# A change to a kernel

A Trainium2 kernel in Tile. Each change is traced through the code before it is run; then its result is given, and at the end why.

## The inputs

From the reference program:

~~~python
D_MODEL = 1024
BATCH = 1
SEQ = 512
DEPTH = 1
GRID_W = 64
CTX_LEN = 256
N_DIR = 2
GDN_HEADS = 8
GDN_DK = 128
GDN_DV = 128
GDN_CHUNK = 64
CONV_K = 3
HGRN_HEADS = 8
HGRN_DK = 128
HGRN_DV = 128
HGRN_CHUNK = 64
D_FF = 4 * D_MODEL
EPS = 1e-6
QKV_W = GDN_HEADS * (2 * GDN_DK + GDN_DV)
IN_WIDTHS = (
    QKV_W,
    GDN_HEADS * GDN_DV,
    N_DIR * GDN_HEADS,
    N_DIR * GDN_HEADS,
    N_DIR * HGRN_HEADS * HGRN_DK,
    HGRN_HEADS * HGRN_DK,
    HGRN_HEADS * HGRN_DV,
    HGRN_HEADS * HGRN_DV,
    2 * D_MODEL,
)
IN_TOTAL = sum(IN_WIDTHS)
kernel_name = "hybrid_gdn_hgrn2_dit_block"
_drawn_inputs = setup_inputs
def setup_inputs(seed: int = 0) -> dict:
    key = jax.random.key(seed)
    ks = jax.random.split(key, 20)
    f32 = jnp.float32
    def nrm(k, shape, scale):
        return scale * jax.random.normal(k, shape, f32)
    dt = jnp.exp(jax.random.uniform(ks[10], (DEPTH, N_DIR, GDN_HEADS), f32,
                                    float(np.log(1e-3)), float(np.log(1e-1))))
    return {
        "x": nrm(ks[0], (BATCH, SEQ, D_MODEL), 1.0),
        "c": nrm(ks[1], (BATCH, D_MODEL), 1.0),
        "ctx": nrm(ks[2], (BATCH, CTX_LEN, D_MODEL), 1.0),
        "c_ctx": nrm(ks[3], (D_MODEL,), 1.0),
        "w_ada": nrm(ks[4], (DEPTH, D_MODEL, 6 * D_MODEL), 0.5 * D_MODEL ** -0.5),
        "b_ada": nrm(ks[5], (DEPTH, 6 * D_MODEL), 0.02),
        "norm_g": 1.0 + nrm(ks[6], (DEPTH, 4, D_MODEL), 0.02),
        "w_in": nrm(ks[7], (DEPTH, D_MODEL, IN_TOTAL), D_MODEL ** -0.5),
        "conv_w": nrm(ks[8], (DEPTH, CONV_K, CONV_K, QKV_W), 1.0 / CONV_K),
        "gdn_a_log": jnp.log(jax.random.uniform(ks[9], (DEPTH, N_DIR, GDN_HEADS), f32, 1.0, 16.0)),
        "gdn_dt_bias": dt + jnp.log(-jnp.expm1(-dt)),
        "gdn_norm_w": 1.0 + nrm(ks[11], (DEPTH, GDN_DV), 0.02),
        "hgrn_lb_logits": nrm(ks[12], (DEPTH + 1, N_DIR, HGRN_HEADS * HGRN_DK), 0.5),
        "hgrn_norm_w": 1.0 + nrm(ks[13], (DEPTH, HGRN_DV), 0.02),
        "w_branch_a": nrm(ks[14], (DEPTH, GDN_HEADS * GDN_DV, D_MODEL), (GDN_HEADS * GDN_DV) ** -0.5),
        "w_branch_b": nrm(ks[15], (DEPTH, HGRN_HEADS * HGRN_DV, D_MODEL), (HGRN_HEADS * HGRN_DV) ** -0.5),
        "w_out": nrm(ks[16], (DEPTH, D_MODEL, D_MODEL), D_MODEL ** -0.5),
        "w_mlp_in": nrm(ks[17], (DEPTH, D_MODEL, D_FF), D_MODEL ** -0.5),
        "w_mlp_out": nrm(ks[18], (DEPTH, D_FF, D_MODEL), D_FF ** -0.5),
    }
def setup_inputs(seed=0):
    import zlib
    import numpy as np
    out = dict(_drawn_inputs(seed))
    spreads = {}
    factors = {'ctx': 3.489,
     'c_ctx': 5.464,
     'norm_g': 4.098,
     'gdn_norm_w': 8.0,
     'hgrn_lb_logits': 6.091,
     'hgrn_norm_w': 8.0}
    for name, (base, spread) in spreads.items():
        noise = np.random.default_rng([zlib.crc32(name.encode()), seed]).standard_normal(out[name].shape)
        drawn = base * np.exp(spread * noise) if base else spread * noise
        out[name] = jnp.asarray(drawn.astype(out[name].dtype))
    for name, factor in factors.items():
        out[name] = (out[name] * factor).astype(out[name].dtype)
    return out
~~~

## The kernel

This version passes the check below. Parts that the changes do not touch are left out, as marked.

~~~python
from contextlib import ExitStack
from heapq import heappop, heappush
from itertools import cycle
import numpy as np
import concourse.bacc as bacc
import concourse.bass as bass
import concourse.tile as tile
from concourse import mybir
from concourse.bass_utils import run_bass_kernel_spmd
F32 = mybir.dt.float32
F32R = mybir.dt.float32r
BF16 = mybir.dt.bfloat16
# ... lines 13 to 16 left out
PSUM = bass.MemoryType.PSUM
DRAM = bass.MemoryType.DRAM
P = 128
NK = 8
TL, TC = 512, 256
T = TL + TC
NB, NBL = 6, 4
NH = 8
# ... lines 25 to 37 stand in the diff
TOP = 1200
NRAW = 2
NSPLIT = 4
def uses():
    ada = [("ada", s, j) for s in range(12) for j in range(4)]
    names, late = ada[:16], ada[16:]
    for i, n in enumerate(ORDER_DENSE + [(w, c) for w in ("wb", "wa") for c in range(NK)]):
        names.append(n)
        if late and i >= ADA_FROM + ADA_STEP * (32 - len(late)):
            names.append(late.pop(0))
    names += [("wo", k) for k in range(NK)]
    names += [("m1", c) for c in range(NSPLIT)] * 2 + [("m1", c) for c in range(NSPLIT, 16)]
    names += [("m2", 0, ch, p) for ch in range(2) for p in range(8)]
    names += [("m1", c) for c in range(16, 32)]
    names += [("m2", 1, ch, p) for ch in range(2) for p in range(8)]
    return names
def ada_tiles(s):
    return [2 * s, 2 * s + 1, 8 + 2 * s, 9 + 2 * s] if s < 4 else list(range(4 * s, 4 * s + 4))
PIECES = {n: i for i, n in enumerate(dict.fromkeys(uses()))}
def colpiece(w, c0):
    return w[:, c0 : c0 + P].reshape(NK, P, P).transpose(1, 0, 2).reshape(P, NK * P)
def pack_weights(d):
    w_in, ada = d["w_in"][0], d["w_ada"][0]
    out = np.empty((len(PIECES), P, NK * P), np.float32)
    offs = {"k": OK_, "q": OQ, "v": OV, "ga": OGA, "f0": OF, "f1": OF + 1024, "qb": OQB, "ib": OI, "gb": OGB, "mg": OMG}
# ... lines 63 to 93 left out
def pack_consts():
# ... lines 95 to 118 left out
    for l, w in enumerate(LEVELS):
# ... lines 120 to 122 left out
    s = np.zeros((64, 34), np.float32)
    s[:32, :32] = np.eye(32)
    s[32:, :32] = np.eye(32)
    s[0, 32] = s[2, 32] = s[1, 33] = s[3, 33] = 1.0
    return s
# ... lines 128 to 138 stand in the diff
    @staticmethod
# ... lines 140 to 145 stand in the diff
        for c in x.shape[1:]:
            n *= c
        return n
    @staticmethod
    def packets(x):
        n, run = 1, 1
        dims = list(x.ap)
        for s, c in dims:
            n *= c
        for s, c in reversed(dims if bass.MemoryType.DRAM in str(x.space) else dims[1:]):
# ... lines 156 to 159 left out
    def cost(self, e, op, o, ins, kw, start):
        n = max([self.free(x) for x in [o] + ins[:1]])
        ps = any(bass.MemoryType.PSUM in str(x.space) for x in [o] + ins)
        if e == "pe":
            if op == "transpose":
                return 0.11
# ... lines 166 to 183 stand in the diff
            return op != "memset"
        if any(bass.MemoryType.PSUM in str(x.space) for x in [o] + ins):
            return False
        return op in ("tensor_copy", "tensor_scalar", "tensor_tensor", "scalar_tensor_tensor")
    def note(self, e, op, a, kw):
        aps = [x for x in list(a) + list(kw.values()) if hasattr(x, "tensor") and hasattr(x, "ap")]
        o, ins = aps[0], aps[1:]
        t = [x for x in a if x in TABLES]
# ... lines 192 to 198 stand in the diff
            self.t["dma"] = max(start + 1.0, self.t["dma"]) + (r * 9 + by * 0.037) / 14000
            fin = self.t["dma"] + 1.4
        else:
            c = self.cost(e, op, o, ins, kw, start)
            if e == "pe":
# ... lines 204 to 206 left out
                    c *= 1.8
            fin = start + c
            if e in self.lock and self.shared(e, op, o, ins):
                q = self.lock["pool" if e == "dve" else "dve"]
                if q > start:
# ... lines 212 to 221 stand in the diff
        self.real, self.name, self.clock, self.engine = real, name, clock, real.engine
    def __getattr__(self, op):
        f = getattr(self.real, op)
        def call(*a, **kw):
            r = f(*a, **kw)
            if self.clock.on:
                self.clock.note(self.name, op, a, kw)
            return r
        return call
def block(ctx: ExitStack, tc, xT, ctxT, x, wp, wab, vec, consts, small, alog, dtb, out, dbg=None):
    nc = tc.nc
    clk = Clock()
    pe, act, dve, pool, sp = (Engine(e, n, clk) for e, n in ((nc.tensor, "pe"), (nc.scalar, "act"), (nc.vector, "dve"), (nc.gpsimd, "pool"), (nc.sync, "sp")))
    dbg = dbg or {}
    cp = ctx.enter_context(tc.tile_pool(name="cp", bufs=1))
    wpool = ctx.enter_context(tc.tile_pool(name="wpool", bufs=2))
    ps = ctx.enter_context(tc.tile_pool(name="ps", bufs=1, space=PSUM))
# ... lines 239 to 246 stand in the diff
    def lb(name):
        return bank(next(lbs), 1, name)
    def gb(name):
        return bank("g", 1, name)
    def dump(name, t):
# ... lines 252 to 254 left out
    with tc.high_priority(offset=3 * TOP):
# ... lines 256 to 261 left out
    ones = cp.tile([P, P], F32, name="ones")
    dve.memset(ones, 1.0)
    colw = cp.tile([P, 1], F32, name="colw")
    dve.memset(colw, 1.0 / P)
    colr = cp.tile([P, 1], F32R, name="colr")
    act.copy(colr, colw)
    epst = cp.tile([P, 1], F32, name="epst")
    dve.memset(epst, EPS)
    hp = ctx.enter_context(tc.tile_pool(name="hp", bufs=1, side="right", reuse_waits="tile"))
# ... lines 271 to 279 left out
    wh = hctx.enter_context(tc.tile_pool(name="wh", bufs=1, side="right", reuse_waits="tile"))
    wk = wctx.enter_context(tc.tile_pool(name="wk", bufs=1, reuse_waits="tile"))
    def stage(name, shape=(P, T)):
        return wk.tile(list(shape), F32, tag="st", bufs=2, name=name)
    xs = []
    with tc.high_priority(offset=3 * TOP):
# ... lines 286 to 304 left out
    def cut(eng=dve):
        if loaded and (p2s or loaded[0][0] not in RES):
            n, raw = loaded.pop(0)
            if n in RES:
                hi, lo = (p2s[0].tile([P, NK * P], F32R, tag=f"u{2 * n[1] + i - 4}", bufs=1, name="wres") for i in range(2))
            elif n in ORDER_DENSE[2:4]:
                hi, lo = (q.tile([P, NK * P], F32R, tag=t, bufs=2 if t == "qBF" else 1, name=t) for q, t in (((wk, "pA"), (wk, "alo")) if n == ORDER_DENSE[2] else ((wh, "qBF"), (wh, "hk"))))
            else:
                hi = wpool.tile([P, NK * P], F32R, tag="whi", bufs=2, name="whi")
                lo = wpool.tile([P, NK * P], F32R, tag="wlo", bufs=2, name="wlo")
# ... lines 315 to 319 left out
    def weights(n, ahead=True):
# ... lines 321 to 325 left out
        m, hi, lo = ready.pop(0)
# ... lines 327 to 330 left out
    def split(x, hi, lo, eng=None):
        act.copy(hi, x)
        (eng or dve).tensor_tensor(lo, x, hi.bitcast(F32), ALU.subtract)
    def mm3g(out, wh, wl, xh, xl, c0, c1, start=True, stop=True, nk=NK):
# ... lines 335 to 346 left out
    with tc.high_priority(offset=3 * TOP):
# ... lines 348 to 364 left out
    sq2 = wh.tile([P, 2, T], F32, tag="hk", bufs=1, name="sq")
# ... lines 366 to 385 left out
    def scale(k):
        (dve if k in XDVE else pool).tensor_tensor(xs[k], xs[k], rstd, ALU.mult)
    def modulate(s):
        row = lb("adarow")
        for k in range(NK):
# ... lines 391 to 394 left out
            else:
                hi = wk.tile([P, 512], F32R, tag=(t := next(his)), bufs=2 if t[0] == "X" else 1, name="ahi")
                act.copy(hi, raw)
                p, t = next(los)
                lo = p.tile([P, 512], F32R, tag=t, bufs=2 if t == "hA" else 1, name="alo")
                dve.tensor_tensor(lo, raw, hi.bitcast(F32), ALU.subtract)
                pe.matmul(row[:4, :], cst[:, k, :], hi, start=k == 0, stop=False)
                pe.matmul(row[:4, :], cst[:, k, :], lo, start=False, stop=k == NK - 1)
            yield
        with tc.high_priority(offset=TOP):
            rs = stage("rs")[:4, :512]
            act.copy(rs, row[:4, :])
        yield
        with tc.high_priority(offset=TOP):
            ada_end(s, rs, row)
            k2 = slice(2 * s, 2 * s + 2)
            dve.tensor_scalar(gsc[:, k2, :], mod[:, 8 + 2 * s : 10 + 2 * s, :], 1.0, None, ALU.add)
            dve.tensor_tensor(gsc[:, k2, :], gsc[:, k2, :], percol(vt[:, V_NORM + 2 * s : V_NORM + 2 * s + 2], 2), ALU.mult)
        for k in range(2 * s, 2 * s + 2):
            full = wk.tile([P, T], F32, tag=f"d{k % 2}", bufs=1, name="full")
            with tc.high_priority(offset=HPRI):
                for j, c0, c1 in ((0, 0, TL), (1, TL, T)):
                    act.activation(hh[k][:, c0:c1], xs[k][:, c0:c1], AF.Identity, bias=mod[:, k, j : j + 1], scale=gsc[:, k, j : j + 1])
                    (dve if k in FDVE else pool).tensor_scalar(full[:, c0:c1], xs[k][:, c0:c1], gsc[:, k, j : j + 1], mod[:, k, j : j + 1], ALU.mult, ALU.add)
                dve.tensor_tensor(hl[k], full, hh[k].bitcast(F32), ALU.subtract)
    finished, blocked, heap, seq = {}, [], [], [0]
    def push(at, prio, gen):
        seq[0] += 1
        heappush(heap, (at, prio, seq[0], gen))
# ... lines 424 to 441 stand in the diff
        a = max(clk.t["dve"], clk.now, clk.lock["pool"]) + 0.17 + n / 960
        b = max(clk.t["pool"], clk.now, clk.lock["dve"]) + 0.12 + n * 0.00225
        return dve if ps or a < b + FAVOUR * (0.12 + n * 0.00225) else pool
    N96 = [P, NB, 16]
    ab = cp.tile([P, 32], F32, name="ab")
# ... lines 447 to 449 left out
    def strengths():
# ... lines 451 to 459 left out
        act.copy(wabs[:, :, 0:32], wab3)
        act.activation(ab[:, 0:16], ab[:, 0:16], AF.Exp)
        dve.tensor_tensor(wabs[:, :, 32:64], wab3, wabs.bitcast(F32)[:, :, 0:32], ALU.subtract)
# ... lines 463 to 522 left out
        act.copy(rows_[:, 0, :], pgr[:96, :P])
# ... lines 524 to 533 left out
    def load_grow(t, h, d, nb, e):
        sp.dma_start(t[:, :nb, :].rearrange("p n c -> p (n c)"), AP(grow.tensor, grow.offset + (e * 16 + d * 8 + h) * NB * P, [[0, P], [1, nb * P]]))
    NZ = 2
    zp = [wk.tile([P, 10, 66], F32, tag=f"zp{i}", bufs=1, name=f"zp{i}") for i in range(NZ)]
    zc = [wk.tile([P, 258], F32, name=f"zc{i}") for i in range(NZ)]
# ... lines 539 to 547 stand in the diff
            act.copy(zc[i][:, 1:257], b[:, :TC])
    def conv_stream():
        for c in range(24):
            yield [("copied", c)] + ([("ctail", c - 2)] if c > 1 else [])
            t, both, ti, dst, dst_t = convs[c]
            i = c % NZ
            w = vt[:, V_CONV + ti * 9 : V_CONV + ti * 9 + 9]
            acc = wk.tile([P, T], F32, tag="acc", bufs=2, name="acc")
            a3 = acc[:, :TL].rearrange("p (r c) -> p r c", r=8)
            for t in range(9):
                src = zp[i][:, t // 3 : t // 3 + 8, t % 3 : t % 3 + 64]
                if t == 0:
                    act.activation(a3, src, AF.Copy, scale=w[:, 0:1])
                    if both:
                        act.activation(acc[:, TL:], zc[i][:, 0:256], AF.Copy, scale=w[:, 3:4])
                    yield there(acc)
                    continue
                dve.scalar_tensor_tensor(a3, src, w[:, t : t + 1], a3, ALU.mult, ALU.add)
                yield "dve"
            if both:
                for t in range(1, 3):
                    src = zc[i][:, t : t + 256]
                    dve.scalar_tensor_tensor(acc[:, TL:], src, w[:, 3 + t : 4 + t], acc[:, TL:], ALU.mult, ALU.add)
                    yield "dve"
            tails.append(acc)
            finish(("taps", c))
    def conv_tails():
        for c in range(24):
            yield [("taps", c)]
            name, both, ti, dst, dst_t = convs[c]
            acc = tails[c]
            n = T if both else TL
            sg = wk.tile([P, T], F32, tag="sg", bufs=1, name="sg")
            act.activation(sg[:, :n], acc[:, :n], AF.Sigmoid)
            yield
            either(n).tensor_tensor(acc[:, :n], acc[:, :n], sg[:, :n], ALU.mult)
            yield
            if dst is not None:
                sp.dma_start(dst, acc[:, :n])
            if dst_t is not None:
                tr = wk.tile([P, T], F32, tag="sg", bufs=1, name="tr")
                dve.transpose(tr, acc)
                yield there(tr)
                to_rows(tr, dst_t)
            finish(("ctail", c))
            finish(name)
# ... lines 594 to 605 left out
    ms_d = dr.tile([16, TL], F32, name="ms_d")
# ... lines 607 to 656 left out
    def solve(bt):
# ... lines 658 to 666 left out
            t_ = wk.tile([96, 2, j, n], F32, tag="pT", bufs=1, name="pT")
# ... lines 668 to 676 left out
    def levels(h):
        wc16 = wk.tile([P, NB, 16], F32, tag="wc", bufs=1, name="wc")
        sp.dma_start(wc16, AP(W_d.tensor, W_d.offset + h * NB * P * 16, [[16, P], [P * 16, NB], [1, 16]]))
        X = [wk.tile([P, NB, P], F32, tag=f"{'X' if h % 3 < 2 else 'd'}{d}", bufs=2 if h % 3 < 2 else 1, name=f"X{d}") for d in range(2)]
        for n0 in (0, 3):
# ... lines 682 to 740 left out
            act.copy(V64[32:64, :, 0:32], nt[32:64])
            act.copy(V64[64:96, :, 32:64], nt[64:96])
            yield there(V64, O64)
            y = mmu(O64, V64, 64, "y64")
            act.copy(U64[32:64, :, 0:32], n_[0:32])
            act.copy(U64[64:96, :, 32:64], n_[96:128])
            act.copy(Xf[0:32, :, 32:64], n_[32:64])
            act.copy(Xf[64:96, :, 96:128], n_[96:128])
            act.copy(Xb[32:64, :, 0:32], n_[0:32])
            act.copy(Xb[96:128, :, 64:96], n_[64:96])
            yield there(y)
            act.copy(yz[0:64, :, 64:128], y[0:64])
            act.copy(yz[64:128, :, 0:64], y[64:128])
            yield there(yz, U64)
            n_ = mmu(yz, U64, 64, "n64")
            yield there(n_)
            act.copy(Xf[0:64, :, 64:128], n_[0:64])
            act.copy(Xb[64:128, :, 0:64], n_[64:128])
            yield
# ... lines 760 to 783 stand in the diff
        yield [("cut", i)]
        m, hi, lo = ready.pop(0)
        assert m == n, (m, n)
        return i, hi, lo
    def used(i):
        finish(("used", i), max(clk.t["pe"], clk.now))
    def loader():
        i = nload[0]
        while queue:
            if i >= NRAW:
                yield [("raw", i - NRAW)]
            load()
            finish(("loaded", i))
            i += 1
            yield 0.0
    def cutter():
        i, n = ncut[0], npre
        his = [0, 1]
        while loaded or queue:
            yield [("loaded", i)]
            name, raw = loaded[0]
            if name in RES:
# ... lines 806 to 813 stand in the diff
                if len(his) > 1:
                    yield [("used", his[-2])]
                loaded.pop(0)
                hi = wpool.tile([P, NK * P], F32R, tag="whi", bufs=2, name="whi")
                act.copy(hi, raw)
                yield
                lo = wpool.tile([P, NK * P], F32R, tag="wlo", bufs=2, name="wlo")
                either(1024).tensor_tensor(lo, raw, hi.bitcast(F32), ALU.subtract)
                ready.append((name, hi, lo))
                finish(("raw", i))
                his.append(n)
                finish(("cut", n))
                n += 1
            i += 1
    CONV, TWO = {"q": 0, "k": 8, "v": 16}, ("f0", "f1", "k", "v", "ib")
# ... lines 829 to 832 left out
    def product(name, n=None):
        kind, h = name
        two = kind in TWO
        if kind in CONV:
            dst = {"q": (q_d[h], None), "k": (kT_d[h], kt_d[h]), "v": (None, vt_d[h])}[kind]
            c = len(convs)
            convs.append((name, two, CONV[kind] + h, *dst))
            def first(a):
# ... lines 841 to 854 stand in the diff
        def gates(p, c):
            if kind == "ib":
                act.copy(st[0][:, c], p)
                return
            act.activation(st[0][:, c], p, AF.Sigmoid)
            act.activation(st[1][:, c], p, AF.Sigmoid, scale=-1.0)
        def first(a):
            st.extend(stage(kind) for _ in range(1 + two))
# ... lines 863 to 868 left out
            if kind == "mg":
                yield
            elif kind == "qb":
# ... lines 872 to 874 left out
            else:
                yield there(s)
                w = V_GW if kind == "ga" else V_HW
                dve.scalar_tensor_tensor(s, a, vt[:, w : w + 1], s, ALU.mult, ALU.mult)
                yield there(s)
            sp.dma_start({"qb": qb_d, "ga": gs_d, "gb": gs_d, "mg": mg_d}[kind][h + 8 * (kind == "gb")], s)
            finish(name)
        def second(b):
# ... lines 883 to 885 left out
            if kind == "ib":
# ... lines 887 to 889 left out
                finish(name)
# ... lines 891 to 893 left out
            finish(name)
        return first, second
    def dense(n):
        i, hi, lo = yield from piece(n)
        na, a = yield from dbank("pl")
        outs = None
# ... lines 900 to 911 stand in the diff
        hi, lo = weights(n, False)
        a, b = mk("pl"), None
        g = [mm3g(a, hi, lo, hh, hl, 0, TL)]
        if kind in TWO:
            b = mk("pc")
            g.append(mm3g(b[:, :TC], hi, lo, hh, hl, TL, T))
# ... lines 918 to 939 stand in the diff
        if not GB:
            GB.append(bank("g", 1, "gg"))
        gg = GB[0][:, 256 * i : 256 * i + 256]
        def ob(name):
            return bank("ol"[i], 1, name)
# ... lines 945 to 948 left out
        if i:
            two = [[x[:, k, :] for k in range(2)] for x in (wk.tile([P, 2, TL], F32, tag=t, bufs=1, name=t) for t in ("pA", "alo"))]
        else:
            two = [[wk.tile([P, TL], F32, tag=f"{t}{d}", bufs=1, name=t) for d in range(2)] for t in ("at", "qg")]
        attn, qg = [[x.rearrange("p (n c) -> p n c", n=NBL) for x in y] for y in two]
# ... lines 954 to 957 left out
        for d in range(2):
            sp.dma_start(attn[d], D_d[h, d])
            load_grow(qg[d], h, d, NBL, 1)
        yield there(vs)
        for n in range(NB):
            act.activation(vs[:, n, :], vs[:, n, :], AF.Copy, scale=skn[:, h, n : n + 1])
        yield there(vs, kt, kT)
        X = Xs[h]
# ... lines 966 to 977 left out
        for st in range(NB):
            at = [((4, 5, 0, 1, 2, 3), (5, 4, 3, 2, 1, 0))[d][st] for d in range(2)]
# ... lines 980 to 998 left out
            for v, tag, sc in ((vk, "vk", sK), (vn, "R", sD)):
                for d, n in enumerate(at):
                    if st >= 2 if v is vn else st < NB - 1:
                        t = wk.tile([P, P], F32, tag=f"{tag}{i}{d}", bufs=1, name=tag)
                        act.activation(t, gg[:, d * P : d * P + P], AF.Copy, scale=sc[:, h, d, n : n + 1])
                        v.append(t)
            if st >= 2:
                if o is None:
                    yield [("mix", h)]
                    o = ob("og")
                for d, n in enumerate(at):
# ... lines 1010 to 1012 left out
            if st < NB - 1:
                for d, n in enumerate(at):
                    pe.matmul(gg[:, d * P : d * P + P], kt[:, n * P : n * P + P], vk[d], start=True, stop=True)
            if st >= 2:
                for d, n in enumerate(at):
                    todo -= 1
                    pe.matmul(o[:, n * P : n * P + P], vn[d], attn[d][:, n, :], start=False, stop=todo == 0)
            if st < NB - 1:
                yield there(gg)
                for d, n in enumerate(at):
                    if st:
                        dve.scalar_tensor_tensor(S[d], S[d], dto[:, n, col[d]], gg[:, d * P : d * P + P], ALU.mult, ALU.add)
                    else:
                        S[d] = wk.tile([P, P], F32, tag=f"S{i}{d}", bufs=1, name="S")
                        act.copy(S[d], gg[:, d * P : d * P + P])
# ... lines 1028 to 1037 stand in the diff
            act.copy(t, o)
            dump(f"oa{h}", t)
        finish(("gdn", h))
    Hs = {}
    def la_(name):
        return bank("ha", 1, name)
    def sb_(name):
        return bank("hb", 1, name)
    def hgrn(h):
        kFB = wh.tile([P, 2, T], F32, tag="kFB", bufs=1, name="kFB")
        T1 = wh.tile([P, 2, T], F32, tag="T1", bufs=1, name="T1")
        q = wh.tile([P, TL], F32, tag="qh", bufs=1, name="qh")
# ... lines 1050 to 1055 left out
        for d in range(2):
            act.activation(T1[:, d, :], T1[:, d, :], AF.Identity, bias=lbt[:, d * 8 + h : d * 8 + h + 1], scale=olb[:, d * 8 + h : d * 8 + h + 1])
        yield there(kFB)
        for d in range(2):
            act.activation(kFB[:, d, :], kFB[:, d, :], AF.Copy, scale=olb[:, d * 8 + h : d * 8 + h + 1])
# ... lines 1061 to 1117 left out
    def states(h):
# ... lines 1119 to 1131 left out
        for d, n in enumerate((0, 3)):
            pe.matmul(p0[:, (2 + d) * P : (3 + d) * P], kt[d][:, n, :], v[:, n, :], start=False, stop=d == 1)
        yield
        for d in range(2):
            act.copy(S[d][0], p0[:, d * P : d * P + P])
# ... lines 1137 to 1139 left out
        p1 = sb_("hS1")
        for st in (1, 2):
            for d, n in enumerate((st, 3 - st)):
# ... lines 1143 to 1147 left out
        o = sb_("oh")
        for n in range(NBL):
            pe.matmul(o[:, n * P : n * P + P], v[:, n, :], A[:, n, :], start=n == 0, stop=False)
        for st in range(NBL):
            for d, n in enumerate((st, 3 - st)):
                ns = slice(n * P, n * P + P)
                pe.matmul(o[:, ns], S[d][st], qBF[:, 1 - d, ns], start=False, stop=st == NBL - 1 and d == 1)
        yield
# ... lines 1156 to 1162 stand in the diff
            dump(f"ob{h}", t)
        finish(("hgrn", h))
    def start():
        mks = (dn, hb, lambda n: bank("g", 1, n), lambda n: bank("o", 1, n))
        sets = [modulate(s) for s in range(4)]
        with tc.high_priority(offset=2 * TOP):
            squares()
        for k in range(NK):
            next(sets[0])
# ... lines 1172 to 1175 left out
        next(sets[0])
        scale(0)
        scale(1)
        cut()
        cut()
        four = [dense_first(t, mk) for t, mk in zip(ORDER_DENSE, mks)]
        for s in range(1, 4):
            todo = 8 if s > 1 else 0
            for k in range(NK):
                if k == LAG[s] and s > 1:
                    next(sets[s - 1])
                if k == LAG[s] + 1:
                    next(sets[s - 1], None)
                    scale(2 * s)
                    scale(2 * s + 1)
                next(sets[s])
                if todo and k >= GAP[s]:
                    next(four[-todo % 4])
                    todo -= 1
            for _ in range(todo):
                next(four[-todo % 4])
                todo -= 1
        next(sets[3])
        for k in range(8):
            if k == LAST:
                next(sets[3], None)
            next(four[k % 4])
        return four
    def dense_stream(four):
        npiece[0] = len(four)
        for i, (t, g) in enumerate(zip(ORDER_DENSE, four)):
            while True:
                try:
                    next(g)
                except StopIteration as e:
                    a, b = e.value
                    break
                yield "pe"
# ... lines 1214 to 1222 stand in the diff
            yield from ada_flush()
        for w, nrm in (("wb", 1), ("wa", 0)):
            yield [("norm", nrm)]
            if nrm:
                m0.extend(parts(hp, [("h0", 3), ("h1", 3)], F32, "m0") + [wk.tile([P, TL], F32, tag=f"X{i}", bufs=2, name="m0") for i in range(2)])
            else:
                m = parts(hp, [(f"h{i}", 3) for i in range(2, 8)], F32R, "m")
                mh.extend(m[:NK])
                ml.extend(m[NK : 2 * NK])
            yh, yl = ys[nrm]
            for c in range(NK):
                i, hi, lo = yield from piece((w, c))
                g = wk.tile([P, TL], F32, tag=next(gtags), bufs=1, name="gt")
                sp.dma_start(g, mg_d[8 * nrm + c])
                na, a = yield from dbank("br")
# ... lines 1238 to 1255 stand in the diff
            act.copy(mh[c], g)
            yield there(mh[c])
            dve.tensor_tensor(ml[c], g, mh[c].bitcast(F32), ALU.subtract)
        finish(("branch", nrm, c))
    ada_sum = [None, None]
    def ada(s, j, raw):
        if j == 0:
            ada_sum[0] = wk.tile([P, 512], F32, tag="pT", bufs=1, name="asum")
        t = ada_sum[0]
        for kk in range(2):
# ... lines 1266 to 1268 left out
            else:
                dve.scalar_tensor_tensor(t, raw[:, kk * 512 : kk * 512 + 512], c, t, ALU.mult, ALU.add)
# ... lines 1271 to 1273 left out
    def ada_flush():
        if ada_sum[1] is None:
# ... lines 1276 to 1278 left out
        n, pt = yield from dbank("adat")
# ... lines 1280 to 1337 left out
    def constants():
        con = consts.rearrange("p (n c) -> p n c", c=P)
        sp.dma_start(K, con[:, :1, :])
        tri.append(wk.tile([P, 2, P], F32, tag="gT", bufs=1, name="tri"))
# ... lines 1342 to 1354 left out
        dve.tensor_tensor(lm, le[:, 0:16], le[:, 16:32], ALU.add)
        dve.reciprocal(lm, lm)
        dve.tensor_tensor(lbt, le[:, 0:16], lm, ALU.mult)
        dve.tensor_scalar(olb, lbt, -1.0, 1.0, ALU.mult, ALU.add)
# ... lines 1359 to 1363 left out
    def gram_stream():
        yield from constants()
        yield from strengths()
        for h in range(NH):
            yield [("k", h)]
            yield from gram(h)
    def solve_stream():
        for bt in range(4):
            yield [("gram", 2 * bt), ("gram", 2 * bt + 1)]
            yield from solve(bt)
    def levels_stream():
        for h in range(NH):
            yield [("solve", h // 2)] + ([("gram", NH - 1)] if h > 1 else []) + ([("gdn", h - 3)] if h > 2 else [])
            yield from levels(h)
# ... lines 1378 to 1383 stand in the diff
            yield [("f0", h), ("f1", h), ("qb", h)] + ([("hgrn", h - 2)] if h > 1 else [])
            yield from hgrn(h)
    def states_stream():
        for h in range(NH):
            yield [("hlev", h), ("ib", h)]
            yield from states(h)
        yield from norm(1)
    def norm_stream():
        yield [("gdn", h) for h in range(NH)]
        yield from norm(0)
# ... lines 1394 to 1397 left out
    with tc.manual_schedule(engines={x.engine for x in MANUAL(pe, act, dve, pool, sp)}):
        clk.on = True
        for i in range(len(loaded)):
            finish(("loaded", ncut[0] + i), 0.0)
        for i in range(npre):
            finish(("raw", i), 0.0)
        main = dense_stream(four)
        done = [False]
# ... lines 1406 to 1412 stand in the diff
        while not done[0]:
            resume()
        clk.on = False
    gains()
    wctx.close()
    p2 = ctx.enter_context(tc.tile_pool(name="p2", bufs=1, reuse_waits="tile"))
    p2s.append(p2)
# ... lines 1420 to 1423 left out
    def half(ch):
        return slice(ch * 512, ch * 512 + 512)
    def mmt(o, xh, xl, wh_, wl_, b, start, stop):
        for i, (st, w) in enumerate(((xh, wh_), (xh, wl_), (xl, wh_))):
            for ch, a in enumerate(o):
                pe.matmul(a, st[:, tokens(b)], w[:, half(ch)], start=start and i == 0, stop=stop and i == 2)
    def square_sum(ss, i, t):
        act.activation(junk, t, AF.Square, accum_out=ss[:, i : i + 1])
        if i == 0:
            dve.tensor_scalar(ss[:, 0:1], ss[:, 0:1], 1.0 / 1024, EPS, ALU.mult, ALU.add)
    def inv_rms(ss):
        act.activation(ss[:, 2:3], ss[:, 1:2], AF.Sqrt, bias=ss[:, 0:1], scale=1.0 / 1024)
# ... lines 1436 to 1459 left out
        for ch in range(2):
# ... lines 1461 to 1463 left out
    def residual(b, t, r):
        s2 = sums()
        for ch in range(2):
# ... lines 1467 to 1470 left out
        for ch in range(2):
# ... lines 1472 to 1477 left out
            hi, lo = h2h[ch][:, :, tokens(b)], h2l[ch][:, :, tokens(b)]
# ... lines 1479 to 1484 left out
    for b in (2, 3):
        o = [bank("go"[i], 1, "wo") if b == 2 else hb("wo") for i in range(2)]
        for ch in range(2):
            for k in range(NK):
                w = [t[:, half(ch)] for t in wo[k]]
                mmt(o[ch : ch + 1], mh[k], ml[k], *w, b, k == 0, k == NK - 1)
# ... lines 1491 to 1493 left out
    sf = [sums() for _ in range(NBL)]
    for hf in range(2):
        us = [p2.tile([P, 1024], F32R, tag=f"u{i}", bufs=1, name="u") for i in range(16)]
        uh, ul = ([us[c // 2 * 2 + i][:, half(c % 2)] for c in range(16)] for i in range(2))
        def inner(c, c0, c1):
            hi, lo = weights(("m1", 16 * hf + c))
            a = dn("m1")[:, : c1 - c0]
            mm3(a, hi, lo, hh2, hl2, c0, c1)
# ... lines 1502 to 1505 left out
        n = 0 if hf else NSPLIT
        for c0, c1 in ((0, TL // 2), (TL // 2, TL)):
            for c in range(n):
                inner(c, c0, c1)
# ... lines 1510 to 1516 stand in the diff
                ws.append(weights(("m2", hf, ch, p)))
                if p < end:
                    todo = [(b, p, i) for i in range(2) for b in range(NBL)]
                elif p < 7:
                    continue
                else:
                    todo = [(b, q, i) for b in range(NBL) for q in range(end, 8) for i in range(2)]
# ... lines 1524 to 1527 left out
            for b in range(NBL):
                a = acc[b][:, half(ch)]
                if hf == 0:
                    act.copy(a, o[b])
                    continue
                dve.tensor_tensor(a, o[b], a, ALU.add)
                square_sum(sf[b], ch, a)
                (dve if ch and b == NBL - 1 else pool).tensor_tensor(a, a, g3b[:, half(ch)], ALU.mult)
                if ch == 0:
# ... lines 1537 to 1569 left out
~~~

## The check

Each version is built for the chip and then run in the instruction-level simulator with its race detector on. The run must end, and the outputs must be finite and agree with the reference within bounds. A version can fail by a data race, a semaphore race, a deadlock, NaN or inf, wrong values, a read of memory that it has not written, or a refusal by the build. The simulator fills memory that was never written with NaN and refuses most reads of bytes that still belong to an earlier tile. Tile gives a tile its slot at its first write; tiles of one tag take their slots in the order in which the code first writes them, while other ready work may be reordered; a deadlock over slots is found when the kernel is built. The race detector takes semaphore waits and drains, with what follows from them, as order. Queue order serves between TensorE's matmuls and transposes, except in the row-tile case below; on another engine it does not order a compute instruction's write after an earlier compute instruction's read, whatever the distance. It also counts as data races, when nothing orders them, two engines on one PSUM bank and 32-partition quadrant, reads included; two matmuls from different row tiles of one tiling mode into one bank and quadrant; and two Pool instructions in which different Q7 cores both read or both write the same 16 partitions, the cores being counted from each operand's start partition. A wait on an engine's compute instruction covers its earlier compute instructions. Most reads of SBUF or PSUM bytes last written under another tensor's name are refused, padding included.

## Change 1, to the kernel above

~~~diff
--- before.py
+++ after.py
@@ -25,13 +25,14 @@
 EPS = 1e-6
 LEVELS = (1, 2, 4, 8, 16, 32, 64)
 OQ, OK_, OV, OGA, OA, OF, OQB, OI, OGB, OMG = 0, 1024, 2048, 3072, 4096, 4128, 6176, 7200, 8224, 9248
-ORDER_DENSE = [('k', 0), ('f0', 0), ('qb', 0), ('gb', 0), ('k', 2), ('k', 1), ('k', 4), ('k', 3), ('k', 5), ('f1', 1), ('f0', 1), ('ib', 0), ('ib', 1), ('f1', 0), ('k', 6), ('k', 7), ('q', 0), ('qb', 1), ('v', 0), ('gb', 2), ('gb', 1), ('ga', 0), ('q', 1), ('f1', 2), ('f0', 2), ('v', 1), ('qb', 2), ('ga', 1), ('f0', 3), ('f1', 3), ('qb', 3), ('v', 2), ('q', 2), ('ib', 2), ('ib', 3), ('ga', 2), ('gb', 3), ('f0', 4), ('qb', 4), ('q', 3), ('f1', 5), ('ib', 4), ('ib', 5), ('f0', 5), ('v', 3), ('gb', 4), ('f1', 4), ('ga', 3), ('qb', 5), ('q', 4), ('gb', 5), ('f0', 6), ('v', 4), ('f1', 6), ('ga', 4), ('qb', 6), ('ib', 6), ('ib', 7), ('q', 5), ('gb', 6), ('f0', 7), ('f1', 7), ('v', 5), ('qb', 7), ('ga', 5), ('q', 7), ('gb', 7), ('q', 6), ('v', 6), ('ga', 6), ('v', 7), ('mg', 0), ('ga', 7), ('mg', 1), ('mg', 2), ('mg', 4), ('mg', 3), ('mg', 6), ('mg', 12), ('mg', 7), ('mg', 5), ('mg', 8), ('mg', 10), ('mg', 13), ('mg', 11), ('mg', 9), ('mg', 15), ('mg', 14)]
-ADA_FROM, ADA_STEP = 40, 1.9
+ORDER_DENSE = [('k', 0), ('f0', 0), ('qb', 0), ('gb', 0), ('k', 1), ('k', 2), ('f1', 0), ('k', 3), ('k', 4), ('ib', 0), ('k', 5), ('f1', 1), ('f0', 1), ('k', 6), ('qb', 1), ('gb', 1), ('k', 7), ('ib', 1), ('f1', 2), ('f0', 2), ('qb', 2), ('gb', 2), ('ib', 2), ('v', 0), ('f1', 3), ('f0', 3), ('q', 0), ('qb', 3), ('gb', 3), ('v', 1), ('ib', 3), ('ga', 0), ('q', 1), ('f0', 4), ('f1', 4), ('qb', 4), ('v', 2), ('gb', 4), ('ga', 1), ('q', 2), ('ib', 4), ('f0', 5), ('f1', 5), ('v', 3), ('ga', 2), ('qb', 5), ('gb', 5), ('q', 3), ('ib', 5), ('v', 4), ('f0', 6), ('ga', 3), ('f1', 6), ('q', 4), ('qb', 6), ('gb', 6), ('v', 5), ('ga', 4), ('ib', 6), ('f0', 7), ('q', 5), ('f1', 7), ('ga', 5), ('qb', 7), ('gb', 7), ('v', 6), ('ib', 7), ('q', 6), ('ga', 6), ('v', 7), ('q', 7), ('ga', 7), ('mg', 0), ('mg', 1), ('mg', 2), ('mg', 3), ('mg', 4), ('mg', 5), ('mg', 6), ('mg', 7), ('mg', 8), ('mg', 9), ('mg', 10), ('mg', 11), ('mg', 12), ('mg', 13), ('mg', 14), ('mg', 15)]
+ADA_FROM, ADA_STEP = 42, 1.91
 WHOLE = [[4, 5, 6, 7], [0, 1, 2, 3, 4], [], []]
 LAG, GAP, LAST = [0, 0, 1, 1], [0, 0, 0, 0], 0
 XDVE, FDVE = (0, 1), (0, 1, 6, 7)
 HPRI = 600
 POOL_LO = [('m1', 20), ('m1', 8), ('m1', 6), ('m1', 12), ('m2', 1, 0, 2), ('m2', 1, 0, 1), ('m2', 0, 0, 4), ('m1', 13), ('m2', 1, 1, 3), ('m1', 21), ('m1', 9), ('m1', 30), ('m1', 1), ('m1', 19), ('m2', 0, 0, 6), ('m2', 1, 1, 2), ('m2', 0, 1, 3), ('m2', 1, 1, 0), ('m2', 1, 1, 5), ('m1', 31)]
+SLACK = (0.30, 0.24)
 FAVOUR = 0.50
 def MANUAL(pe, act, dve, pool, sp):
     return pe, act, dve, pool, sp
@@ -128,11 +129,12 @@
 def sub(t, off, dims):
     return AP(t.tensor, t.offset + off, [list(t.ap[0])] + [list(x) for x in dims])
 COLD = (1.7, 3.0)
+TAIL = {"dve": 0.085, "act": 0.1}
 TABLES = (AF.Exp, AF.Sigmoid, AF.Sqrt, AF.Ln)
 class Clock:
     def __init__(self):
         self.t = dict.fromkeys(("pe", "act", "dve", "pool", "sp", "dma"), 0.0)
-        self.there, self.now, self.end, self.on = {}, 0.0, 0.0, False
+        self.there, self.by, self.now, self.end, self.on = {}, {}, 0.0, 0.0, False
         self.loaded = None
         self.lock = {"dve": 0.0, "pool": 0.0}
         self.cold = 0.0
@@ -140,6 +142,9 @@
     def key(x):
         n = x.tensor.name
         return (n, x.offset // 256) if n.startswith("gg") else n
+    def at(self, x, e):
+        k = self.key(x)
+        return self.there.get(k, 0.0) - (0.04 if self.by.get(k) == e else 0.0)
     @staticmethod
     def free(x):
         n = 1
@@ -166,18 +171,19 @@
             m = self.free(ins[1])
             if ins[1].dtype == F32R:
                 return m * 0.000452 if m >= 256 else 0.11
-            return 2 * max(0.112, m * 0.00084)
+            return 0.112 + m * 0.00087 if m <= 128 else m * 0.00168
         if e == "act":
-            return 0.2 + n / 1200 + (0.19 if "accum_out" in kw else 0)
+            scaled = any(hasattr(kw.get(x), "tensor") for x in ("scale", "bias"))
+            return (0.17 if ps else 0.2) + 0.08 * scaled + n / 1200 + (0.2 if "accum_out" in kw else 0)
         if e == "pool":
             return 0.12 + n * (0.00225 if op == "tensor_tensor" else 0.0011)
         if op in ("tensor_copy", "tensor_scalar", "memset"):
-            return 0.22 + n / (960 if ps else 1920)
-        if op == "scalar_tensor_tensor":
-            return 0.24 + n / 960
+            return 0.2 + n / (960 if ps else 1920)
+        if op in ("scalar_tensor_tensor", "copy_predicated"):
+            return 0.21 + n / 960
         if op == "reciprocal":
             return 0.15 + n / 120
-        return 0.17 + n / 960
+        return 0.15 + n / 960
     @staticmethod
     def shared(e, op, o, ins):
         if e == "pool":
@@ -192,7 +198,7 @@
         if t and t[0] != self.loaded:
             self.loaded = t[0]
             self.t[e] = max(self.t[e], self.now) + 1.3
-        start = max([self.t[e], self.now] + [self.there.get(self.key(x), 0.0) for x in ins])
+        start = max([self.t[e], self.now] + [self.at(x, e) for x in ins])
         if e == "sp":
             self.t[e] = start + 0.35
             r, by = max(self.packets(o), self.packets(ins[0]))
@@ -212,10 +218,12 @@
                     fin = max(fin, q + c - (0.2 if e == "dve" else 0.1))
                 self.lock[e] = fin
             self.t[e] = fin
+            self.t[e] -= TAIL.get(e, 0.0)
             fin += 0.17 if e == "pe" else 0.07
-        self.there[self.key(o)] = fin
-        if "accum_out" in kw:
-            self.there[self.key(kw["accum_out"])] = fin
+        for x in (o, kw.get("accum_out")):
+            if x is not None:
+                self.there[self.key(x)] = fin
+                self.by[self.key(x)] = e
         self.end = max(self.end, fin)
 class Engine:
     def __init__(self, real, name, clock):
@@ -239,8 +247,9 @@
     dr = ctx.enter_context(tc.tile_pool(name="dr", bufs=1, space=DRAM))
     def bank(tag, bufs, name, n=512, p=P):
         return ps.tile([p, n], F32, tag=tag, bufs=bufs, name=name)
+    dns = cycle(("da", "db"))
     def dn(name):
-        return bank("d", 2, name)
+        return bank(next(dns), 1, name)
     def hb(name):
         return bank(next(hbs), 1, name)
     hbs, lbs = cycle(("ha", "hb")), cycle(("l", "v"))
@@ -424,18 +433,20 @@
     def finish(key, at=None):
         finished[key] = clk.end if at is None else at
     def have(keys):
-        return all(k in finished for k in keys)
+        return (any if isinstance(keys, tuple) else all)(k in finished for k in keys)
+    def since(keys):
+        return (min if isinstance(keys, tuple) else max)(finished[k] for k in keys if k in finished)
     def resume():
         at, prio, _, gen = heappop(heap)
         clk.now = clk.end = max(clk.now, at)
         w = next(gen, "end")
-        if isinstance(w, list):
+        if isinstance(w, (list, tuple)):
             blocked.append((w, prio, gen))
         elif w != "end":
-            push(clk.end if w is None else max(clk.now, clk.t[w]) if isinstance(w, str) else clk.now + w, prio, gen)
+            push(clk.end + SLACK[0] if w is None else max(clk.now, clk.t[w]) if isinstance(w, str) else clk.now + w + SLACK[1] * (w > 0), prio, gen)
         for b in [b for b in blocked if have(b[0])]:
             blocked.remove(b)
-            push(max([clk.now] + [finished[k] for k in b[0]]), *b[1:])
+            push(max(clk.now, since(b[0]) if b[0] else 0.0), *b[1:])
     def there(*tiles):
         return max([0.0] + [clk.there.get(clk.key(t), 0.0) - clk.now for t in tiles])
     def either(n, ps=False):
@@ -539,9 +550,9 @@
     yz = wk.tile([P, 3, P], F32, name="yz")
     for t in zp + zc + [yz]:
         pool.memset(t, 0.0)
-    convs, tails, ncopied = [], [], [0]
-    def conv_copy(a=None, b=None):
-        i = ncopied[0] % NZ
+    convs, tails = [], []
+    def conv_copy(c, a=None, b=None):
+        i = c % NZ
         if a is not None:
             act.copy(zp[i][:, 1:9, 1:65], a.rearrange("p (r c) -> p r c", r=8))
         if b is not None:
@@ -760,24 +771,34 @@
         Xs[h] = X
         finish(("levels", h))
     Xs = {}
-    jobs, nbank, npiece = [], [0], [0]
-    def later(key, gen):
-        jobs.append((key, gen))
-        finish(("job", len(jobs) - 1))
-    def job_stream():
+    jobs, nbank, npiece = ([], []), [0], [0]
+    held = {"da": ("ev", 1), "db": ("ev", 1), "g": ("ev", ("first", 2, 0)), "o": ("ev", ("first", 3, 0))}
+    given = []
+    def later(key, gen, conv=False):
+        jobs[conv].append((key, gen))
+        finish(("job", conv, len(jobs[conv]) - 1))
+    def job_stream(conv):
         n = 0
         while True:
-            yield [("job", n)]
-            key, gen = jobs[n]
+            yield [("job", conv, n)]
+            key, gen = jobs[conv][n]
             yield from gen
-            finish(("ev", key))
+            if ("ev", key) not in finished:
+                finish(("ev", key))
             n += 1
     def dbank(name):
         n = nbank[0]
         nbank[0] += 1
-        if n > 1:
-            yield [("ev", n - 2)]
-        return n, dn(name)
+        while True:
+            free = [(finished[k], t) for t, k in held.items() if finished.get(k, 1e9) <= clk.now]
+            if free:
+                t = min(free)[1]
+                held[t] = ("ev", n)
+                return n, bank(t, 1, name)
+            yield tuple(held.values())
+    def claim():
+        given.extend(held.pop(t) for t in ("g", "o") if t in held)
+        return given
     def piece(n):
         i = npiece[0]
         npiece[0] += 1
@@ -806,8 +827,8 @@
                 return
             if name[0] == "ada":
                 loaded.pop(0)
-                if name[2] == 0 and name[1] > 4:
-                    yield [("flushed", name[1] - 1)]
+                if name[2] == 0:
+                    yield [("flushed", name[1] - 1) if name[1] > 4 else ("solve", 3)]
                 yield from ada(*name[1:], raw)
                 finish(("raw", i))
             else:
@@ -841,14 +862,12 @@
                 if c >= NZ:
                     yield [("taps", c - NZ)]
                 yield there(a)
-                conv_copy(a=a)
+                conv_copy(c, a=a)
                 if not two:
-                    ncopied[0] += 1
                     finish(("copied", c))
             def second(b):
                 yield there(b)
-                conv_copy(b=b)
-                ncopied[0] += 1
+                conv_copy(c, b=b)
                 finish(("copied", c))
             return first, second
         st = []
@@ -900,12 +919,12 @@
         for _ in mm3g(a, hi, lo, hh, hl, 0, TL):
             yield "pe"
         outs = product(n)
-        later(na, outs[0](a))
+        later(na, outs[0](a), n[0] in CONV)
         if n[0] in TWO:
             nb, b = yield from dbank("pc")
             for _ in mm3g(b[:, :TC], hi, lo, hh, hl, TL, T):
                 yield "pe"
-            later(nb, outs[1](b))
+            later(nb, outs[1](b), n[0] in CONV)
         used(i)
     def dense_first(n, mk):
         kind = n[0]
@@ -918,22 +937,30 @@
         for x in zip(*g):
             yield
         return a, b
-    def last(o, row, mk, gs, sq, more=None):
+    def last(o, row, mk, gs, sq, hi, lo, more=None):
         sp.dma_start(gs, gs_d[row])
         act.activation(sq, o, AF.Square)
+        if more is None:
+            act.activation(hi, o, AF.Square)
         yield there(gs)
         dve.tensor_tensor(gs, o, gs, ALU.mult)
-        yield there(sq, gs)
+        if more is not None:
+            yield there(sq)
+            either(TL).tensor_tensor(sq, sq, more, ALU.add)
+            yield there(sq)
+            act.copy(hi, sq)
+        yield there(gs)
         sp.dma_start(z_d[row], gs)
+        yield there(hi)
+        either(TL).tensor_tensor(lo, sq, hi.bitcast(F32), ALU.subtract)
+        yield there(lo)
         stat = mk("ostat")
-        both = (sq,) if more is None else (more, sq)
-        for n in range(NBL):
-            for i, x in enumerate(both):
-                pe.matmul(stat[:, n : n + 1], x[:, n * P : n * P + P], ones[:, 0:1], start=i == 0, stop=x is sq)
+        for i, x in enumerate((hi, lo)):
+            pe.matmul(stat[:1, :], colr, x, start=i == 0, stop=i == 1)
         yield there(stat)
-        act.copy(sq[:, 0:NBL], stat[:, 0:NBL])
+        act.copy(sq[:1, :], stat[:1, :])
         yield there(sq)
-        sp.dma_start(ms_d[row].rearrange("(n p) -> p n", p=P), sq[:, 0:NBL])
+        sp.dma_start(ms_d[row : row + 1, :], sq[:1, :])
     GB = []
     def gdn(h):
         i = h % 2
@@ -1028,10 +1055,10 @@
             yield
         yield [("ga", h)]
         if i:
-            a_ = wk.tile([P, 2, TL], F32, tag="alo", bufs=1, name="sq")
-            bufs = (a_[:, 0, :], a_[:, 1, :])
+            a_, b_ = (wk.tile([P, 2, TL], dt, tag=t, bufs=1, name="sq") for t, dt in (("alo", F32), ("pA", F32R)))
+            bufs = (a_[:, 0, :], a_[:, 1, :], b_[:, 0, :], b_[:, 1, :])
         else:
-            bufs = tuple(wk.tile([P, TL], F32, tag=t, bufs=1, name="sq") for t in ("at1", "qg0"))
+            bufs = tuple(wk.tile([P, TL], dt, tag=t, bufs=1, name="sq") for t, dt in (("at1", F32), ("qg0", F32), ("qg1", F32R), ("at0", F32R)))
         yield from last(o, h, ob, *bufs, qT)
         if f"oa{h}" in dbg:
             t = wk.tile([P, TL], F32, tag=f"qT{i}", bufs=1, name="dbo")
@@ -1156,7 +1183,8 @@
         yield [("gb", h)]
         gs = wh.tile([P, TL], F32, tag="hv", bufs=1, name="gsl")
         sq = wh.tile([P, TL], F32, tag="hS", bufs=1, name="sq")
-        yield from last(o, 8 + h, sb_, gs, sq)
+        hk = wh.tile([P, 2, TL], F32R, tag="hk", bufs=1, name="hsq")
+        yield from last(o, 8 + h, sb_, gs, sq, hk[:, 0, :], hk[:, 1, :])
         if f"ob{h}" in dbg:
             t = wh.tile([P, TL], F32, tag="khat", bufs=2, name="dbo2")
             act.copy(t, o)
@@ -1214,9 +1242,9 @@
             used(i)
             outs = product(t)
             keys = (0, 1) if i == 0 else (("first", i, 0), ("first", i, 1))
-            later(keys[0], outs[0](a))
+            later(keys[0], outs[0](a), t[0] in CONV)
             if b is not None:
-                later(keys[1], outs[1](b))
+                later(keys[1], outs[1](b), t[0] in CONV)
         nbank[0] = 2
         for t in ORDER_DENSE[4:]:
             yield from dense(t)
@@ -1238,18 +1266,18 @@
                 for _ in mm3g(a, hi, lo, yh, yl, 0, TL):
                     yield "pe"
                 used(i)
-                later(na, branch(nrm, c, a, g))
+                later(na, branch(nrm, c, a, g, na))
                 yield from ada_flush()
         yield [("branch", 0, NK - 1)]
     m0, mh, ml, ys = [], [], [], {}
     gtags = cycle(("sg", "zp0", "zp1"))
-    def branch(nrm, c, a, g):
+    def branch(nrm, c, a, g, key):
         yield there(a)
         if nrm:
             dve.tensor_tensor(m0[c], g, a, ALU.mult)
         else:
             dve.tensor_tensor(g, g, a, ALU.mult)
-            finish(("ev", 0))
+            finish(("ev", key))
             yield there(g)
             pool.tensor_tensor(g, g, m0[c], ALU.add)
             yield there(g)
@@ -1378,6 +1406,8 @@
     def gdn_stream(i):
         for h in range(i, NH, 2):
             yield [("q", h), ("v", h), ("levels", h)] + ([("gram", NH - 1)] if i else [])
+            if h < 2:
+                yield claim()
             yield from gdn(h)
     def hgrn_stream():
         for h in range(NH):
@@ -1406,7 +1436,7 @@
         def ended():
             yield from main
             done[0] = True
-        for prio, gen in ((5, ended()), (-2, job_stream()), (-1, cutter()), (-1, loader()), (4, conv_stream()), (1, conv_tails()),
+        for prio, gen in ((5, ended()), (-2, job_stream(False)), (-2, job_stream(True)), (-1, cutter()), (-1, loader()), (4, conv_stream()), (1, conv_tails()),
                           (0, gram_stream()), (0, solve_stream()), (0, levels_stream()), (0, gdn_stream(0)), (0, gdn_stream(1)),
                           (0, hgrn_stream()), (0, states_stream()), (0, norm_stream())):
             push(0.0, prio, gen)
@@ -1510,7 +1540,7 @@
         for c in range(n, 16):
             inner(c, 0, TL)
         for ch in range(2):
-            o = [bank(t, n, "m2") for t, n in ((("ha", 1), ("hb", 1), ("l", 1), ("v", 1)), (("d", 2),) * 2 + (("g", 1), ("o", 1)))[ch]]
+            o = [bank(t, n, "m2") for t, n in ((("ha", 1), ("hb", 1), ("l", 1), ("v", 1)), (("da", 1), ("db", 1), ("g", 1), ("o", 1)))[ch]]
             end = 6 if hf and ch else 7
             ws = []
             for p in range(8):
~~~

### Trace

1. Hunks in order.
 - `ORDER_DENSE` and `ADA_FROM, ADA_STEP` change the weight order; `SLACK` is new.
 - `TAIL`, `by`, `at` and the `cost` constants change the clock model.
 - `dn` moves from tag `d` with 2 buffers to tags `da` and `db` with 1 each.
 - `have`, `since` and `resume` accept tuples, meaning any key.
 - `conv_copy` takes `c`.
 - Jobs split into two queues. `dbank` takes any of `da, db, g, o`; `claim` withdraws `g` and `o`.
 - The cutter waits for `("solve", 3)` before ada 4.
 - `last` adds `hi`/`lo` and an F32R column sum through `colr`. Its callers pass more buffers (`pA`, `qg1`, `at0`, `hk`).
 - `branch` gets `key`; `gdn_stream` yields `claim()`; phase two uses `da, db, g, o`.

2. PSUM count. Before, `d` held 2 banks, with `g, o, ha, hb, l, v` at one each, so 8. After, `da, db` plus the same six is 8. The printed `d` user in the m2 list is rewritten. For `inner`, the two tags alternate as two slots did.

3. Does the initial `held` describe who owns each bank?
 - `mks = (dn, hb, g, o)` over the first four pieces, `('k',0), ('f0',0), ('qb',0), ('gb',0)`.
 - k0 is in `TWO`, so `mk("pl")` gives `da` and `mk("pc")` gives `db`. f0 takes `ha` and `hb`, qb takes `g`, gb takes `o`.
 - `keys = (0, 1) if i == 0`, so `("ev", 1)` is k0's second half. It runs after the first half in the conv queue, so it covers both banks.
 - `("first", 2, 0)` and `("first", 3, 0)` are the keys that `later` gets for qb and gb. These match.

4. `dbank` by hand, first trip: `nbank[0] = 2`, n = 2.
 - If nothing is free, it yields `tuple(held.values())`. `have` uses `any`, and `since` returns the earliest finished time.
 - At that time `finished.get(k, 1e9) <= clk.now` is true, so the loop ends. Then `held[t] = ("ev", 2)`.
 - A middle trip reuses a tag only after its key finished, so the readers were issued earlier in code order. Could a PE write wait for a reader queued behind it? Between `dbank` users, no.
 - Once `claim` has popped `g` and `o`, a stale tuple wakes the main stream early. It tests again against `da, db` and yields a new tuple.

5. `claim`: gdn(0) or gdn(1), whichever comes first, pops both keys into `given`. The list form requires all of them, so `GB` and `ob` start only after the dense readers of `g` and `o` were issued. The second stream pops nothing and gets the same non-empty list. Any other users of `gb(name)` during the scheduled part would be in lines left out.

6. Two job queues: can a conv pair be separated, or mix its index?
 - `conv` is `n[0] in CONV`, so both halves of one product enter one queue, adjacent and in order.
 - `i = c % NZ` now uses the product's own `c`: c = 0 → 0, 1 → 1, 23 → 1, as `conv_stream` computes it. Before c = 2 overwrites `zp0`, `first` yields `("taps", 0)`.
 - Stage tiles belong to non-conv jobs only, still sequential. No shared slot is split.

7. `branch` finishes `("ev", key)` after the DVE read of `a`, the last use of the bank. `job_stream` no longer overwrites that time. Branch 1 reads `a` once and ends.

8. Ada placement: 88 dense entries plus 16 branch entries, i = 0..103.
 - First late tile at i = 42; the last threshold is 42 + 1.91·31 = 101.21, so i = 102, before `("wa", 7)`. All 32 are placed.
 - Spacing keeps at least one dense piece between `(s, 3)` and `(s+1, 0)`, so `ada_flush` runs between them.
 - Ada(11,3) is cut before wa7, and the flush follows wa7 at the latest, before the wait on `("branch", 0, 7)`. The body of the flush is left out.
 - Does `("solve", 3)` wait for something behind the cutter? It needs k0..k7, whose last piece is index 16, and solve 0..3. The k pieces all come before entry 42 in the cutter's order.

9. `last` numerically.
 - Before, `ones[:, 0:1]` gave a sum over 128 partitions. Now `colr` holds `1.0 / P`, a mean. Does the unchanged `norm` read a value 128 times smaller?
 - Both rows `h` and `8 + h` go through `last`, so both branches change by one common factor, √128 if `norm` divides again. GDN's `more` is scaled with its squares.
 - After that the path is products with weights and gates, additions and `w_out`. `residual` and `inv_rms` with `1.0 / 1024` point to an RMS norm after `w_out`, which removes a common factor. What remains is a stronger epsilon, small beside HGRN's mean squares. The `norm` and residual bodies are left out, so this closes by scale invariance, not by equality.

10. `last` layout and dtypes.
 - `colr` [128,1] as stationary with `x` [128,512] F32R gives `stat[:1, :]`, 512 fp32, one bank. Column t is token t.
 - The old DMA placed `(n p)` at n·128 + p; the new row goes to `ms_d[row]` in the same order.
 - `hi` is written by ACT as F32R and `lo` by DVE or Pool from SBUF only, so both sources are legal. The PE reads `hi` and `lo`, both written.
 - `stat` takes the bank of `o` after both ACT squares and the DVE product were issued.

11. Buffers in `last`.
 - For i = 1, `pA` is `attn` and `alo` is `qg`; for i = 0, `at0, at1, qg0, qg1` are the same two. All are last read in the NB loop, before `last`, so first writes wait only for issued readers.
 - For HGRN, `hk` joins `hv` and `hS`, which `states` already reuses there. Could hgrn(h+1) hold `hk` then? Its later use is in lines left out; the printed lines show only start-up uses.

12. Clock changes alter order, not data; Tile adds the semaphores. A changed order could meet slot waits at `gt` (`zp0`, `sg`) in wb. The 16 `mg` pieces and `("norm", 1)` stand between the last conv product, q7, and wb.

13. Weighing: no printed line gives a certain fault. The riskiest new access is a dense write into `g` or `o` beside other bank users, closed by `free = [...]` in `dbank` and by `yield claim()`. A hidden user of `g`, or `hk` held across heads, would give a slot deadlock. The changed mean is second, closed by the common factor. The forecast is a pass, with deadlock as the main alternative.

Verdict before the run: it passes the check (chance of passing: 69 in 100).

### Result

The version passed the check. It also gave the right result on a Trainium2 chip.

## Why change 1 passed

A near version deadlocked:

~~~text
DeadlockException: Deadlock detected!
Tile pT_4861 (needed by I-4862, InstTensorTensor from kernel.py::234) is waiting for a slot of tag 'pT' (without tag= or offset=, a tile's tag is its name) of pool 'wk' (bufs=1); all of that tag's slots are held by asum_4583.
If the tiles on a line above must be live at the same time, raise bufs= for their tag or give some of them another tag.
  line 1595, in kernel: with tile.TileContext(nc, schedule_with_timeline_sim=True) as tc:
~~~

From that version to this one:

~~~diff
--- before.py
+++ after.py
@@ -26,6 +26,6 @@
 LEVELS = (1, 2, 4, 8, 16, 32, 64)
 OQ, OK_, OV, OGA, OA, OF, OQB, OI, OGB, OMG = 0, 1024, 2048, 3072, 4096, 4128, 6176, 7200, 8224, 9248
-ORDER_DENSE = [('k', 0), ('f0', 0), ('qb', 0), ('gb', 0), ('k', 2), ('k', 1), ('k', 4), ('k', 3), ('k', 5), ('f1', 1), ('f0', 1), ('ib', 0), ('ib', 1), ('f1', 0), ('k', 6), ('k', 7), ('q', 0), ('qb', 1), ('v', 0), ('gb', 2), ('gb', 1), ('ga', 0), ('q', 1), ('f1', 2), ('f0', 2), ('v', 1), ('qb', 2), ('ga', 1), ('f0', 3), ('f1', 3), ('qb', 3), ('v', 2), ('q', 2), ('ib', 2), ('ib', 3), ('ga', 2), ('gb', 3), ('f0', 4), ('qb', 4), ('q', 3), ('f1', 5), ('ib', 4), ('ib', 5), ('f0', 5), ('v', 3), ('gb', 4), ('f1', 4), ('ga', 3), ('qb', 5), ('q', 4), ('gb', 5), ('f0', 6), ('v', 4), ('f1', 6), ('ga', 4), ('qb', 6), ('ib', 6), ('ib', 7), ('q', 5), ('gb', 6), ('f0', 7), ('f1', 7), ('v', 5), ('qb', 7), ('ga', 5), ('q', 7), ('gb', 7), ('q', 6), ('v', 6), ('ga', 6), ('v', 7), ('mg', 0), ('ga', 7), ('mg', 1), ('mg', 2), ('mg', 4), ('mg', 3), ('mg', 6), ('mg', 12), ('mg', 7), ('mg', 5), ('mg', 8), ('mg', 10), ('mg', 13), ('mg', 11), ('mg', 9), ('mg', 15), ('mg', 14)]
-ADA_FROM, ADA_STEP = 40, 1.9
+ORDER_DENSE = [('k', 0), ('f0', 0), ('qb', 0), ('gb', 0), ('k', 1), ('k', 2), ('f1', 0), ('k', 3), ('k', 4), ('ib', 0), ('k', 5), ('f1', 1), ('f0', 1), ('k', 6), ('qb', 1), ('gb', 1), ('k', 7), ('ib', 1), ('f1', 2), ('f0', 2), ('qb', 2), ('gb', 2), ('ib', 2), ('v', 0), ('f1', 3), ('f0', 3), ('q', 0), ('qb', 3), ('gb', 3), ('v', 1), ('ib', 3), ('ga', 0), ('q', 1), ('f0', 4), ('f1', 4), ('qb', 4), ('v', 2), ('gb', 4), ('ga', 1), ('q', 2), ('ib', 4), ('f0', 5), ('f1', 5), ('v', 3), ('ga', 2), ('qb', 5), ('gb', 5), ('q', 3), ('ib', 5), ('v', 4), ('f0', 6), ('ga', 3), ('f1', 6), ('q', 4), ('qb', 6), ('gb', 6), ('v', 5), ('ga', 4), ('ib', 6), ('f0', 7), ('q', 5), ('f1', 7), ('ga', 5), ('qb', 7), ('gb', 7), ('v', 6), ('ib', 7), ('q', 6), ('ga', 6), ('v', 7), ('q', 7), ('ga', 7), ('mg', 0), ('mg', 1), ('mg', 2), ('mg', 3), ('mg', 4), ('mg', 5), ('mg', 6), ('mg', 7), ('mg', 8), ('mg', 9), ('mg', 10), ('mg', 11), ('mg', 12), ('mg', 13), ('mg', 14), ('mg', 15)]
+ADA_FROM, ADA_STEP = 42, 1.91
 WHOLE = [[4, 5, 6, 7], [0, 1, 2, 3, 4], [], []]
 LAG, GAP, LAST = [0, 0, 1, 1], [0, 0, 0, 0], 0
@@ -33,5 +33,5 @@
 HPRI = 600
 POOL_LO = [('m1', 20), ('m1', 8), ('m1', 6), ('m1', 12), ('m2', 1, 0, 2), ('m2', 1, 0, 1), ('m2', 0, 0, 4), ('m1', 13), ('m2', 1, 1, 3), ('m1', 21), ('m1', 9), ('m1', 30), ('m1', 1), ('m1', 19), ('m2', 0, 0, 6), ('m2', 1, 1, 2), ('m2', 0, 1, 3), ('m2', 1, 1, 0), ('m2', 1, 1, 5), ('m1', 31)]
-SLACK = (0.50, 0.50)
+SLACK = (0.30, 0.24)
 FAVOUR = 0.50
 def MANUAL(pe, act, dve, pool, sp):
@@ -828,6 +828,6 @@
             if name[0] == "ada":
                 loaded.pop(0)
-                if name[2] == 0 and name[1] > 4:
-                    yield [("flushed", name[1] - 1)]
+                if name[2] == 0:
+                    yield [("flushed", name[1] - 1) if name[1] > 4 else ("solve", 3)]
                 yield from ada(*name[1:], raw)
                 finish(("raw", i))
~~~

The tight place is tag `pT` of pool `wk`, `bufs=1`. The printed code shows two users: `t_ = wk.tile([96, 2, j, n], F32, tag="pT", ...)` in `solve`, and `ada_sum[0] = wk.tile([P, 512], F32, tag="pT", bufs=1, name="asum")` in `ada`. An `asum` tile stays live over `j` = 0 to 3, until its flush.

Here the cutter yields `("flushed", name[1] - 1) if name[1] > 4 else ("solve", 3)` whenever `name[2] == 0`. So `asum` of set 4 is first written only after the last solve has been issued; later sets follow the previous flush. The two users never interleave.

The near version tested `name[1] > 4`, so set 4 waited for its load but for no solve. Its message shows the result: `pT_4861`, needed by I-4862 (InstTensorTensor), waits while `asum_4583` holds the only slot. Likely `asum`'s remaining accesses stood behind that instruction; the message does not name them.

The kernel before the change also lacked the wait. No printed wait ordered the two users there; the issue order from its clock kept them apart. The near version kept its `ORDER_DENSE` and `ADA_FROM, ADA_STEP = 40, 1.9`, with `SLACK = (0.50, 0.50)`, and lost that order. The new order and slack may also place solve earlier; each alone is not run. The rule comes from the message and the code: one slot, one live holder.

The trace in hindsight. Step 10 speaks of both ACT squares of `o`, which holds only for HGRN: GDN passes `more`, so `o` is squared once and `hi` is a copy of `sq`. Step 8 came nearest to the cause: it read the `("solve", 3)` wait and showed that it cannot block, since `('k', 7)` is entry 16 and the first late ada follows entry 42. It never asked what the wait protects; `pT` and `asum` appear nowhere, and step 12 considered slot waits only at `zp0` and `sg`. The forecast of a pass therefore rested on other closures. Two of the named doubts, `hk` held across heads and the mean from `colr`, depended on left-out lines of `hgrn`, `norm` and `residual`. The result settles both for this check: no slot deadlock, and values within bounds. The chip run also gave the right result.

To carry over. When a change reorders work issued under a simulated clock, list the tiles that share a `bufs=1` tag across separate streams, and find the explicit wait that keeps one stream's tile from being first written while the other stream still needs the slot.
